# A change to a kernel

A Trainium2 kernel in Tile. Each change is traced through the code before it is run; then its result is given, and at the end why.

## The inputs

From the reference program:

~~~python
D_MODEL = 1024
BATCH = 1
SEQ = 256
DEPTH = 2
GRID_W = 64
CTX_LEN = 256
HG_HEADS = 8
HG_DK = 128
HG_DV = 128
HG_WIDTH = HG_HEADS * HG_DK
HG_CHUNK = 32
AT_HEADS = 8
AT_KV_HEADS = 2
AT_HEAD_DIM = 128
AT_GROUP = AT_HEADS // AT_KV_HEADS
AT_WIDTH = AT_HEADS * AT_HEAD_DIM
AT_KV_WIDTH = AT_KV_HEADS * AT_HEAD_DIM
AT_BLOCK = 128
ROPE_THETA = 10000.0
MB_INNER = 2 * D_MODEL
MB_HEAD_DIM = 64
MB_HEADS = MB_INNER // MB_HEAD_DIM
MB_STATE = 128
MB_GROUPS = 4
MB_HEADS_PER_GROUP = MB_HEADS // MB_GROUPS
MB_CONV = 5
MB_CHUNK = 128
MB_BC_WIDTH = MB_GROUPS * MB_STATE
MB_CONV_DIM = MB_INNER + 2 * MB_BC_WIDTH
FFN_HIDDEN = ((8 * D_MODEL + 3 * 256 - 1) // (3 * 256)) * 256
IN_SIZES = (HG_WIDTH,) * 5 + (AT_WIDTH, AT_KV_WIDTH, AT_KV_WIDTH) + (MB_INNER, MB_CONV_DIM, 2 * MB_HEADS) + (3 * D_MODEL,)
IN_WIDTH = sum(IN_SIZES)
IN_SPLITS = tuple(int(s) for s in np.cumsum(IN_SIZES)[:-1])
DN_ALPHA = (2 * DEPTH) ** 0.25
DN_BETA = (8 * DEPTH) ** -0.25
~~~

The reference program's inputs, by name, type and shape:

~~~text
x: float32 [1, 256, 1024]
c: float32 [1, 1024]
ctx: float32 [1, 256, 1024]
c_ctx: float32 [1024]
w_mod: float32 [2, 1024, 6144]
b_mod: float32 [2, 6144]
w_in: float32 [2, 1024, 14912]
hg_lb: float32 [2, 2, 1024]
hg_gnorm: float32 [2, 128]
at_qnorm: float32 [2, 128]
at_knorm: float32 [2, 128]
mb_conv_w: float32 [2, 5, 3072]
mb_conv_b: float32 [2, 3072]
mb_dt_bias: float32 [2, 2, 32]
mb_a_log: float32 [2, 2, 32]
mb_d: float32 [2, 32]
mb_norm: float32 [2, 2048]
w_br_hg: float32 [2, 1024, 1024]
w_br_at: float32 [2, 1024, 1024]
w_br_mb: float32 [2, 2048, 1024]
w_out: float32 [2, 1024, 1024]
ln1_g: float32 [2, 1024]
ln1_b: float32 [2, 1024]
w_ffn_in: float32 [2, 1024, 5632]
w_ffn_out: float32 [2, 2816, 1024]
ln2_g: float32 [2, 1024]
ln2_b: float32 [2, 1024]
~~~

## The kernel

This version passes the check below. Parts that the changes do not touch are left out, as marked.

~~~python
import math
from contextlib import ExitStack
import concourse.bass as bass
import concourse.tile as tile
from concourse import mybir
F32 = mybir.dt.float32
F32R = mybir.dt.float32r
I32 = mybir.dt.int32
AF = mybir.ActivationFunctionType
ALU = mybir.AluOpType
AX = mybir.AxisListType.X
P = 128
DM = 1024
ND = 8
# ... lines 15 to 19 left out
T = SEQ + CTX
ALPHA = (2 * DEPTH) ** 0.25
FFN = 2816
# ... lines 23 to 28 left out
O_MZ, O_MX, O_DT, O_GT = 6656, 8704, 11776, 11840
O_MB, O_MC = O_MX + 2048, O_MX + 2560
# ... lines 31 to 34 left out
def vw(ap, off, dims):
    return bass.AP(ap.tensor, ap.offset + off, [list(ap.ap[0])] + [list(d) for d in dims])
# ... lines 37 to 47 left out
    live = [a, b]
# ... lines 49 to 56 left out
class Weave:
    def __init__(self):
        self.side, self.n = iter(()), 0
    def __call__(self, main, side, nm, ns, lead=0, lag=0):
        side, n, j = chain(self.side, side), self.n + ns, 0
        for i, _ in enumerate(main):
# ... lines 63 to 69 left out
class Weights:
    def __init__(self, net, raw, hl, ahead, split_ahead):
        self.net, self.nc = net, net.nc
        self.raw, self.hl = raw, hl
# ... lines 74 to 77 left out
    def add(self, key, parts, split=True):
        self.specs.append((key, parts, split))
    def _load(self, i):
        parts = self.specs[i][1]
        t = self.raw.tile([P, 1024], F32, tag="raw", name="wraw")
# ... lines 83 to 90 left out
    def _split(self, i):
# ... lines 92 to 94 left out
        hi = self.hl.tile([P, 1024], F32R, tag="wh", name="wh")
        lo = self.hl.tile([P, 1024], F32R, tag="wl", name="wl")
# ... lines 97 to 99 left out
    def take(self, key):
        i = self.pos
        assert self.specs[i][0] == key, (self.specs[i][0], key)
        self.pos += 1
        while self.loaded < min(len(self.specs), i + 1 + self.ahead):
            self._load(self.loaded)
            self.loaded += 1
        while self.splitted < min(len(self.specs), i + 1 + self.split_ahead):
            self._split(self.splitted)
            self.splitted += 1
        if self.specs[i][2]:
            return self.st.pop(i)
        return self.rt.pop(i)[1]
class Net:
    def __init__(self, tc, io, ctx, dbg=None):
        self.tc, self.nc, self.io = tc, tc.nc, io
# ... lines 116 to 119 left out
        self.wraw = pool("wraw", bufs=4)
        self.whl = pool("whl", bufs=3)
        self.wp = pool("wp", bufs=1)
        self.dp = pool("dp", bufs=1, space=bass.MemoryType.DRAM)
        self.psg = pool("psg", bufs=3, space=bass.MemoryType.PSUM)
# ... lines 125 to 130 left out
    def a(self, dt=F32, name="a"):
        return self.wp.tile([P, 512], dt, tag="a", name=name, bufs=self.n_a)
# ... lines 133 to 141 left out
    def pg(self):
        return self.psg.tile([P, 512], F32, tag="g", name="g")
    def ps(self, name="s"):
        return self.pss.tile([P, 512], F32, tag="s", name=name)
    def act(self, out, in_, f, **k):
        return self.nc.scalar.activation(out, in_, f, **k)
    def tt(self, out, a, b, op):
        return self.nc.vector.tensor_tensor(out=out, in0=a, in1=b, op=op)
# ... lines 150 to 161 left out
        if self.dbgs is not None and name in self.dbgs:
# ... lines 163 to 174 left out
    def setup(self):
        nc, io, cp = self.nc, self.io, self.cp
        c = self.s(16)
        nc.sync.dma_start(out=c, in_=io["cc"])
# ... lines 179 to 192 left out
        for l in range(DEPTH):
            v = cp.tile([P, NV], F32, name=f"vec{l}")
            nc.gpsimd.dma_start(out=v, in_=io["pack"][l])
# ... lines 196 to 201 left out
        nc.gpsimd.dma_start(out=self.ident, in_=io["k_ident"])
        self.neg = cp.tile([P, 2, P], F32, name="neg")
        nc.gpsimd.dma_start(out=self.neg, in_=io["k_neg"])
        self.hmask = cp.tile([P, 6, 32], F32, name="hmask")
        nc.gpsimd.dma_start(out=self.hmask, in_=io["k_hmask"])
    def par(self, l, o, n=1):
        return self.vec[l][:, o:o + n]
    def lower_bounds(self):
        h = self.s(32)
        self.nc.gpsimd.dma_start(out=h, in_=self.io["lb"])
# ... lines 212 to 214 left out
    def mod_spec(self, l, j, c):
        w = self.io["w_mod"][l][256 * c:256 * c + 256, 512 * j:512 * j + 512]
        self.w.add(("mod", l, j, c), [w.rearrange("(k p) c -> p k c", p=P)], False)
    def mod_step(self, l, j, c):
        if c == 0:
            self.mps = self.ps("mod")
        raw = self.w.take(("mod", l, j, c))
# ... lines 222 to 233 left out
        return self.lay[l]["mod"][:, 8 * i:8 * i + 8, :]
    def plan_tick(self):
        if self.tick_plan < len(self.ticks):
            self.mod_spec(*self.ticks[self.tick_plan])
            self.tick_plan += 1
    def tick(self):
        if self.tick_run < self.tick_plan:
            self.mod_step(*self.ticks[self.tick_run])
            self.tick_run += 1
    HALF = ((0, 256, 1), (256, 512, 0))
    def many(self, n, dt=F32, name="m"):
        return [self.a(dt, name) for _ in range(n)]
    def load_x(self, d0, d1):
        for d in range(d0, d1):
            t = self.a(name="xin")
            self.nc.scalar.dma_start(out=t, in_=self.io["xt"][:, d, :])
            self.xa[d] = t
    def new_h(self):
        self.hh, self.hl = self.many(ND, F32R, "hh"), self.many(ND, F32R, "hl")
    def modulate_first(self, d0, d1):
        sc = self.s(16)[:, 0:2 * (d1 - d0)].rearrange("p (d v) -> p d v", v=2)
        self.ts(sc, self.mod(0, 1)[:, d0:d1], 1.0, ALU.add)
        for d in range(d0, d1):
            h = self.a(name="h")
            for t0, t1, v in self.HALF:
                self.ts(h[:, t0:t1], self.xa[d][:, t0:t1], sc[:, d - d0, v:v + 1], ALU.mult,
                        self.mod(0, 0)[:, d, v:v + 1], ALU.add)
            self.split(self.hh[d], self.hl[d], h)
    def spill_x(self, q0):
        self.xd = self.dp.tile([P, ND, T], F32, name="xd")
        for d in range(ND):
            self.nc.gpsimd.dma_start(out=self.xd[:, d, q0:T], in_=self.xa[d][:, q0:T])
    def reload_x(self, l, q0):
        self.xa = self.many(ND, name="xa")
        for d in range(ND):
            x = self.xa[d][:, q0:T]
            self.nc.gpsimd.dma_start(out=x, in_=(self.xd if l else self.io["xt"])[:, d, q0:T])
            if l == 0:
                self.act(x, x, AF.Copy, scale=ALPHA)
    def mm3(self, out, xh, xl, yh, yl, first, last):
        self.mm(out, xh, yh, first, False)
        self.mm(out, xh, yl, False, False)
# ... lines 276 to 295 stand in the diff
        t = self.b_raw(F32, "rawp")
        for m in range(2):
            for j in self.raw_parts(ln):
                ps = self.pg()
                for k in range(ND):
                    a, b = (z[:, k % 4, P * m:P * m + P] for z in w[k // 4])
                    o = RAW * j
                    self.mm3(ps[:, 0:RAW], a, b, ln["raw"][k][:, o:o + RAW], ln["raw"][k][:, 2 * RAW + o:3 * RAW + o],
                             k == 0, k == ND - 1)
                o = RAW * (2 * m + j)
                e = out[m][j] = t[:, o:o + RAW]
                self.act(e, ps[:, 0:RAW], AF.Copy)
        self.tick()
        return out
    def raw_parts(self, ln):
        return (0, 1) if ln["q0"] == 0 else (1,)
    def raw_end(self, ln, e, j):
        mul, add = ln["rows"]
        z = e[:, 0:256]
        o = 256 * j - ln["q0"]
        self.tt(z, z, mul[:, o:o + 256], ALU.mult)
        self.stt(z, add[:, o:o + 256], e[:, 256:257], z, ALU.mult, ALU.add)
        return z, e[:, 257:258]
    def raw_split(self, ln):
        if ln["ga"] is None:
            return
        for d in range(len(ln["raw"]), len(ln["r"]) if len(ln["r"]) >= self.PIVOT else 0):
            z = self.b_raw()
            ln["raw"].append(z)
            g2 = self.modf[:, 0]
            for j in self.raw_parts(ln):
                x = ln["r"][d][:, 256 * j:256 * j + 256]
                hi, lo = (z[:, o:o + 256] for o in (RAW * j, 2 * RAW + RAW * j))
                g = g2[:, 2 * d + 1 - j:2 * d + 2 - j]
                self.act(hi, x, AF.Copy, scale=g)
                self.stt(lo, x, g, hi, ALU.mult, ALU.subtract)
            gh, gl = ln["gb"]
            self.act(vw(z, 256, [[RAW, 2], [1, 2]]), gh[:, 4 * d:4 * d + 4].rearrange("p (j i) -> p j i", i=2), AF.Copy)
            self.nc.vector.tensor_copy(vw(z, 2 * RAW + 256, [[RAW, 2], [1, 2]]),
                                       gl[:, 4 * d:4 * d + 4].rearrange("p (j i) -> p j i", i=2))
    def unit_t(self, key, js):
        out = {j: self.pg() for j in js}
        for h in range(0, ND, 4):
            wh, wl = self.w.take((key, h))
            for j in js:
                for tt in (0, 1):
                    t0 = 256 * j + P * tt
                    for k in range(h, h + 4):
                        self.mm3(out[j][:, 256 * tt:256 * tt + 256], self.hh[k][:, t0:t0 + P], self.hl[k][:, t0:t0 + P],
                                 wh[:, k - h], wl[:, k - h], tt + k == 0, tt + k == ND)
        self.tick()
        return out
    def acc(self, out, pairs):
        n = len(pairs)
        for i, (l, r) in enumerate(pairs):
            self.mm(out, l, r, i == 0, i == n - 1)
    def hgrn_plan(self, l, p):
        w = self.io["w_in"][l]
        for n, o in (("hi", O_HI), ("hq", O_HQ), ("hff", O_HFF), ("hfb", O_HFB), ("hg", O_HG)):
            self.plan_w((n, l, p), w, [(o + 256 * p, 256)])
    def hgrn_in(self, l, p, wc, st):
# ... lines 357 to 359 left out
        ps = self.unit_t(("hi", l, p), (0, 1))
# ... lines 361 to 365 left out
        ps = self.unit_f(("hq", l, p), [(q0, T)] * 2)
# ... lines 367 to 374 left out
        for dr, n in enumerate(("hff", "hfb")):
            ps = self.unit_f((n, l, p), [(0, T)] * 2)
# ... lines 377 to 386 left out
        ps = self.unit_t(("hg", l, p), (0, 1) if wc else (1,))
# ... lines 388 to 393 left out
    def hgrn_head(self, l, st, m, wc, oh, ol):
# ... lines 395 to 399 left out
        tiles = range(b0 // P, 4)
# ... lines 401 to 420 left out
        def blocks(dst, o, rhs, kk):
            for j, tt in enumerate(tiles):
# ... lines 423 to 432 left out
        ps = self.ps("small")
# ... lines 434 to 450 left out
        for h in (32, 64):
            for j, tt in enumerate(tiles):
# ... lines 453 to 465 left out
        ps = self.ps("far")
        for j, tt in enumerate(tiles):
            s, t, i = P * tt, P * (tt ^ 1), tt % 2
            self.mm(ps[:, P * j:P * j + P], K[:, T * i + s:T * i + s + P], Q[:, T * (1 - i) + t:T * (1 - i) + t + P])
        grow(128)
        off = self.a(name="off")
        self.act(off[:, 0:P * ntl], ps[:, 0:P * ntl], AF.Copy)
        yield
        ps = self.ps("cross")
        for s in range(2):
            for dr in range(2):
                self.mm(ps[:, SEQ * s:SEQ * s + SEQ], K[:, T * dr + P * s:T * dr + P * s + P],
                        Q[:, T * (1 - dr) + CTX:T * (1 - dr) + T], dr == 0, dr == 1)
        crs = self.a(name="crs")
        self.act(crs, ps, AF.Copy)
        yield
        po = self.ps("o")
        for j, tt in enumerate(tiles):
            pr = [(att[:, P * j:P * j + P], v[tt]), (off[:, P * (j ^ 1):P * (j ^ 1) + P], v[tt ^ 1])]
            if tt >= 2:
                pr += [(crs[:, SEQ * s + P * (tt - 2):SEQ * s + P * (tt - 2) + P], v[s]) for s in range(2)]
            self.acc(po[:, P * j:P * j + P], pr)
        yield
        sq = self.a(name="sq")
        n = P * ntl
        self.act(sq[:, 0:n], po[:, 0:n], AF.Square)
        r = self.s(4)[:, 0:ntl]
        self.nc.vector.tensor_reduce(out=r, in_=vw(sq, 0, [[P, ntl], [1, P]]), op=ALU.add, axis=AX)
        self.ts(r, r, 1.0 / P, ALU.mult, RMS_EPS, ALU.add)
        self.rsqrt(r, ntl)
        og = sq
        for j, tt in enumerate(tiles):
            g = st["g"][tt // 2][:, 256 * (tt % 2) + P * m:256 * (tt % 2) + P * m + P]
            self.stt(og[:, P * j:P * j + P], po[:, P * j:P * j + P], r[:, j:j + 1], g, ALU.mult, ALU.mult)
        ps = self.ps("oT")
        for j in range(ntl):
            self.tr(ps[:, P * j:P * j + P], og[:, P * j:P * j + P])
        gn = self.par(l, V_GN)
        self.act(oh[:, b0:T], ps[:, 0:n], AF.Copy, scale=gn)
        self.stt(ol[:, b0:T], ps[:, 0:n], gn, oh[:, b0:T], ALU.mult, ALU.subtract)
        yield
    def ssd_dt_plan(self, l):
        self.w.add(("dt", l), [self.io["w_in"][l][:, O_DT:O_DT + 64].rearrange("(k p) c -> p k c", p=P)])
    def ssd_dt(self, l):
# ... lines 510 to 516 stand in the diff
        self.ts(lay["a"], lay["a"], -1.0, ALU.mult)
        x, m, y, r, z, p = (self.a(name=n)[:, 0:N] for n in ("dx", "dm", "dy", "dr", "dz", "dp"))
        for sg in range(2):
            self.ts(x[R * sg:R * sg + R], ps[0:R, N * sg:N * sg + N], self.par(l, V_DTB)[0:R], ALU.add)
        self.ts(m, x, 0.0, ALU.max)
        self.act(y, x, AF.Abs)
        self.act(y, y, AF.Exp, scale=-1.0)
        self.ts(r, y, 2.0, ALU.add)
        nc.vector.reciprocal(out=r, in_=r)
        self.tt(z, y, r, ALU.mult)
        self.tt(z, z, z, ALU.mult)
        self.ts(p, z, 1.0 / 15.0, ALU.mult)
        for c in (13, 11, 9, 7, 5, 3):
            self.stt(p, p, 1.0 / c, z, ALU.add, ALU.mult)
        self.ts(r, r, 2.0, ALU.mult)
        self.stt(r, p, 1.0, r, ALU.add, ALU.mult)
        dt = z
        self.tt(dt, y, r, ALU.mult)
        self.tt(dt, dt, m, ALU.add)
        self.act(y, m, AF.Exp, scale=-1.0)
        self.tt(y, y, r, ALU.mult)
        self.tt(y, y, m, ALU.add)
        self.act(y, y, AF.Ln)
        ln = r
        self.stt(ln, x, 0.0, y, ALU.min, ALU.add)
        da, one, s = p, m, x
        self.ts(da, dt, lay["a"], ALU.mult)
        nc.vector.memset(one, 1.0)
        for sg in range(2):
            f, b = slice(R * sg, R * sg + 32), slice(R * sg + 32, R * sg + R)
            nc.vector.tensor_tensor_scan(out=s[f], data0=one[f], data1=da[f], initial=0.0, op0=ALU.mult, op1=ALU.add)
            rv = lambda t: vw(t[b], N - 1, [[-1, N]])
            nc.vector.tensor_tensor_scan(out=rv(s), data0=one[b], data1=rv(da), initial=0.0, op0=ALU.mult, op1=ALU.add)
        sd = self.dp.tile([R, T + SEQ], F32, name=f"sd{l}")
        for sg in range(2):
            nc.gpsimd.dma_start(out=sd[:, N * sg:N * sg + N], in_=s[R * sg:R * sg + R])
        es = one
        self.act(es[R:P], s[R:P], AF.Exp)
        nc.gpsimd.dma_start(out=sd[:, T:T + SEQ], in_=es[R:P])
        pt = y
        self.tt(pt, ln, s, ALU.subtract)
        we = z
        self.ts(we[0:32], pt[0:32], s[0:32, N - 1:N], ALU.add)
        self.ts(we[32:R], pt[32:R], s[32:R, 0:1], ALU.add)
        self.last = self.act(we[0:R], we[0:R], AF.Exp)
        ps = self.ps("dtT")
        for j in range(2):
            self.tr(ps[:, P * j:P * j + P], pt[:, P * j:P * j + P])
            self.tr(ps[:, N + R * j:N + R * j + R], we[0:R, P * j:P * j + P])
        tk = self.cp.tile([P, 6, R], F32, tag="tk", name="tk")
        nc.vector.tensor_copy(vw(tk, 0, [[R, 2], [2 * R, 2], [1, R]]), vw(ps, 0, [[P, 2], [R, 2], [1, R]]))
        nc.vector.tensor_copy(vw(tk, 4 * R, [[1, 2 * R]]), ps[:, N:N + 2 * R])
        return sd, tk
    def ssd_plan_x(self, l, g):
# ... lines 571 to 581 stand in the diff
    def evac(self, ps, t0):
        r = self.a(name="craw")
        self.act(r[:, t0:T], ps[:, 0:T - t0], AF.Copy)
        return r
    def conv(self, l, r, n, t0):
        ns = (T - t0) // 256
        u = self.a(name="u")
        cw = vw(self.vec[l], V_CW, [[24, 5], [1, 24]])
        self.act(u[:, t0:T], r[:, t0:T], AF.Identity, scale=cw[:, 2, n:n + 1], bias=self.vec[l][:, V_CB + n:V_CB + n + 1])
        for j in (0, 1, 3, 4):
            d = j - 2
            w = [[256, ns], [1, 256 - abs(d)]]
            o = vw(u, t0 + max(0, -d), w)
            self.stt(o, vw(r, t0 + max(0, d), w), cw[:, j, n:n + 1], o, ALU.mult, ALU.add)
        return u
    def ssd_in(self, l, g, wc, st, early=None):
        q0 = 0 if wc else CTX
        st["x"] = []
        if early:
            ln, raws, more = early
            ps = self.unit_f(("bc", l, g), [(0, T), (q0, T)])
            bc = [self.evac(ps[0], 0), self.evac(ps[1], q0)]
            run(more)
            rs = [self.many(2, name="craw") for _ in range(2)]
            for i in range(2):
                for m, j, e in self.tiles(raws[i]):
                    z, bias = self.raw_end(ln, e, j)
                    self.act(rs[i][m][:, 256 * j:256 * j + 256], z, AF.Identity, bias=bias)
            for i in range(2):
# ... lines 611 to 617 stand in the diff
            bc = None
        st["B"] = self.conv(l, bc[0] if bc else self.evac(ps[0], 0), 16 + g, 0)
        st["C"] = self.conv(l, bc[1] if bc else self.evac(ps[1], q0), 20 + g, q0)
        st["raw"] = [u[:, t0:T] for u, t0 in [(x, 0) for x in st["x"]] + [(st["B"], 0), (st["C"], q0)]]
        yield
    def silus(self, tiles):
        for u in tiles:
            with self.tc.issue_after(self.last.ins):
                self.last = self.act(u, u, AF.Silu)
        yield
    def ssd_z(self, l, g, wc, zs):
        q0 = 0 if wc else CTX
        for i in range(2):
            ps = self.unit_f(("mz", l, g, i), [(q0, T)] * 2)
            for m in range(2):
                z = self.a(name="z")
                self.act(z[:, q0:T], ps[m][:, 0:T - q0], AF.Copy)
                zs.append(z)
            yield
    def ssd_scan(self, l, g, st, dts, wc, ys):
        nc, lay = self.nc, self.lay[l]
        sd, tk = dts
        ts = T + SEQ
        q0 = 0 if wc else CTX
        segs = (0, 1) if wc else (1,)
        s0, ns = segs[0], len(segs)
        xt, bt = [self.b(name="xt") for _ in range(2)], self.a(name="bt")
        xs = lambda tt, o, n: xt[tt // 2][:, 512 * (tt % 2) + o:512 * (tt % 2) + o + n]
        for tt in range(4):
            ps = self.ps("xtok")
            for i in range(4):
                self.tr(ps[:, P * i:P * i + P], st["x"][i][:, P * tt:P * tt + P])
            self.act(xs(tt, 0, 512), ps, AF.Copy)
            yield
        ps = self.ps("Btok")
        for tt in range(4):
            self.tr(ps[:, P * tt:P * tt + P], st["B"][:, P * tt:P * tt + P])
        self.act(bt, ps, AF.Copy)
        yield
        cb = self.b(name="cb")
        for sg in segs:
            ps = self.ps("cb")
# ... lines 660 to 759 left out
        p2 = self.ps("csum3")
        for j in range(nt):
            self.mm(p2[:, 2 * j:2 * j + 2], c[:, P * j:P * j + P], self.cmb[:, 0:2])
        r = self.s(4)[:, 0:nt]
        self.ts(r, vw(p2, 0, [[2, nt]]), scale * DM, ALU.mult, eps, ALU.add)
        self.rsqrt(r, nt)
        return self.spread(r, nt)
    def attn_plan(self, l, names):
        for n, i in names:
            o = {"ak": O_AK, "av": O_AV, "aq": O_AQ}[n] + 256 * i
            self.plan_w((n, l, i), self.io["w_in"][l], [(o, 256)])
    def rms_tok(self, ps, scale):
        sq = self.a(name="sq")
        self.act(sq, ps, AF.Square)
        r = self.s(4)
        self.nc.vector.tensor_reduce(out=r, in_=vw(sq, 0, [[P, 4], [1, P]]), op=ALU.add, axis=AX)
        self.ts(r, r, 1.0 / (P * scale * scale), ALU.mult, RMS_EPS / (scale * scale), ALU.add)
        self.rsqrt(r, 4)
        return r
    def rotate(self, l, key, src, dst, lat):
        lay = self.lay[l]
        if not lat:
            self.tt(vw(dst, 0, [[P, 4], [1, P]]), vw(src, 0, [[P, 4], [1, P]]), vw(lay[key + "n"], 0, [[0, 4], [1, P]]), ALU.mult)
            return
        t = self.a(name="rot")
        tab = lay[key + "r"]
        for j in range(2):
            o = 256 * j
            self.tt(vw(dst, o, [[P, 2], [1, P]]), vw(src, o, [[P, 2], [1, P]]), vw(tab, P * j, [[0, 2], [1, P]]), ALU.mult)
            self.tt(vw(t, o, [[P, 2], [2, 64], [1, 2]]), vw(src, o + 1, [[P, 2], [2, 64], [-1, 2]]),
                    vw(tab, 256 + P * j, [[0, 2], [2, 64], [1, 2]]), ALU.mult)
        self.tt(dst, dst, t, ALU.add)
    def attn_tables(self, l):
        nc, io, e = self.nc, self.io, self.lay[l]
        rp, gn, tb = self.a(name="ropes"), self.a(name="qkn"), self.b(name="rtab")
        nc.gpsimd.dma_start(out=rp, in_=io["k_rope"].rearrange("p a b c -> p (a b c)"))
        for i, (key, name) in enumerate((("q", "at_qnorm"), ("k", "at_knorm"))):
            w = e[key + "n"] = gn[:, P * i:P * i + P]
            nc.gpsimd.dma_start(out=w, in_=io[name][l:l + 1, :].to_broadcast([P, P]))
            r = e[key + "r"] = tb[:, 512 * i:512 * i + 512]
            self.tt(vw(r, 0, [[P, 2], [1, P]]), vw(rp, 0, [[P, 2], [1, P]]), vw(w, 0, [[0, 2], [1, P]]), ALU.mult)
            for j in range(2):
# ... lines 802 to 817 stand in the diff
            for tt in range(4):
                o = 256 * (tt % 2) + P * h
                self.tr(pt[:, P * tt:P * tt + P], rows[tt // 2][:, o:o + P])
            self.act(self.kT[h], pt, AF.Copy)
        yield
        ps = self.unit_t(("av", l, 0), (0, 1))
        vt = self.b(name="vt")
        self.vt = [vt[:, 0:512], vt[:, 512:1024]]
        for j in range(2):
            self.act(self.vt[j], ps[j], AF.Copy)
        yield
    def attn_q(self, l, i, wc, st):
        ps = self.unit_t(("aq", l, i), (0, 1) if wc else (1,))
        qr = self.b(name="qr")
        qs, rs = [qr[:, 0:512], qr[:, 512:1024]], [None, None]
        for j in ps:
            rs[j] = self.rms_tok(ps[j], QSCALE)
            self.rotate(l, "q", ps[j], qs[j], j == 1)
        st[i] = (qs, rs)
        yield
    def attn_head(self, l, h, q, wc, oh, ol):
        nc = self.nc
        qs, rs = q
        kh = h // 4
        b0 = 0 if wc else CTX
        kT = self.kT[kh]
        v = [self.vt[s // 2][:, 256 * (s % 2) + P * kh:256 * (s % 2) + P * kh + P] for s in range(4)]
        qT = self.a(name="qT")
        ps = self.ps("qT")
        for tt in range(b0 // P, 4):
            o = 256 * (tt % 2) + P * (h % 2)
            self.tr(ps[:, P * tt:P * tt + P], qs[tt // 2][:, o:o + P])
        self.act(qT[:, b0:T], ps[:, b0:T], AF.Copy)
        yield
        def soft(ps, o, n, tt, p):
            r = rs[tt // 2][:, 2 * (tt % 2) + h % 2:2 * (tt % 2) + h % 2 + 1]
            m = self.s(3)
            nc.vector.tensor_reduce(out=m[:, 0:1], in_=ps[:, o:o + n], op=ALU.max, axis=AX)
            self.stt(m[:, 1:2], m[:, 0:1], -1.0, r, ALU.mult, ALU.mult)
            self.act(p[:, o:o + n], ps[:, o:o + n], AF.Exp, scale=r, bias=m[:, 1:2], accum_out=m[:, 2:3])
            nc.vector.reciprocal(out=m[:, 2:3], in_=m[:, 2:3])
            self.ts(p[:, o:o + n], p[:, o:o + n], m[:, 2:3], ALU.mult)
# ... lines 860 to 876 left out
        for tt in (2, 3):
# ... lines 878 to 898 left out
    def partial_plan(self, key, w, r0, kt):
        for c in range(4):
            self.plan_w(key + (c,), w[P * r0:P * (r0 + kt), :], [(256 * c, 256)], kt)
    def partial(self, key, o, dst, first, q0):
        for c in range(4):
            if callable(o):
                o = o()
            if not dst:
                dst += self.many(ND, name="acc")
            kt = len(o[0])
            ps = self.unit_f(key + (c,), [(q0, T)] * 2, o, kt)
# ... lines 910 to 917 left out
    def gates_plan(self, l, br, cs=range(4)):
        for c in cs:
            self.plan_w(("gt", l, br, c), self.io["w_in"][l], [(O_GT + DM * br + 256 * c, 256)])
    def dram(self, name):
        return self.dp.tile([P, ND, T], F32, name=name)
    def gate_first(self, l, acc, q0):
        n = T - q0
        self.yd = self.dram(f"ym{l}")
        for c in range(4):
            ps = self.unit_f(("gt", l, 2, c), [(q0, T)] * 2)
# ... lines 928 to 935 left out
    def gates(self, l, br, q0, cs=range(4), f=AF.Sigmoid):
        n = T - q0
        for c in cs:
            ps = self.unit_f(("gt", l, br, c), [(q0, T)] * 2)
# ... lines 940 to 957 left out
    def branch_plan(self, key, w):
        for c in range(4):
            self.plan_w(key + (c,), w, [(256 * c, 256)])
    def branch(self, l, br, key, o, q0, out=None):
# ... lines 962 to 965 left out
        for c in range(4):
# ... lines 967 to 972 left out
            ps = self.unit_f(key + (c,), [(q0, T)] * 2, o)
# ... lines 974 to 983 left out
    def resid(self, l, i, src, d, r, x, q0):
        for t0, t1, v in self.HALF:
            if t0 >= q0:
                self.stt(r[:, t0:t1], src[:, t0 - q0:t1 - q0], self.mod(l, i)[:, d, v:v + 1],
                         x[:, t0:t1], ALU.mult, ALU.add)
    def out_plan(self, l):
        for c in range(4):
            self.plan_w(("wo", l, c), self.io["w_out"][l], [(256 * c, 256)])
    def out_proj(self, l, y, q0):
        ln = self.ln_begin(q0, self.xa, (l, V_L1G, V_L1B, (l, 3)))
        for c in range(4):
            ps = self.unit_f(("wo", l, c), [(q0, T)] * 2, y)
# ... lines 996 to 1006 left out
    def ln_add(self, ln, r):
# ... lines 1008 to 1012 left out
        if len(rs) == np:
            pv = self.a(name="pivot")[:, 0:n]
            self.act(pv, self.colmean([t[:, q0:T] for t in rs * (4 // np)], n), AF.Copy, scale=ND / 4.0)
# ... lines 1016 to 1026 left out
    def ln_stats(self, ln):
# ... lines 1028 to 1033 left out
        for i, c in enumerate((c1, c2)):
# ... lines 1035 to 1049 left out
    def spread(self, x, nt):
# ... lines 1051 to 1054 left out
        ps = self.ps("spread")
        for i, z in enumerate((hi, lo)):
# ... lines 1057 to 1060 left out
    def gains(self, ln, l, ig, ib, nxt):
        v = self.vec[l]
        g, b = v[:, ig:ig + ND], v[:, ib:ib + ND]
# ... lines 1064 to 1074 left out
        hl = ln["gb"] = [self.cp.tile([P, 32], F32R, tag=n, name=n) for n in ("gbh", "gbl")]
        for i, z in enumerate((g2, b2)):
            self.nc.vector.tensor_copy(vw(gb, i, [[4, 8], [2, 2]]), vw(z, 1, [[2, 8], [-1, 2]]))
        self.split(*hl, gb)
    def post_norm(self, ln, raws):
        q0, r = ln["q0"], ln["r"]
        g2, b2 = self.modf[:, 0], self.modf[:, 1]
        mul, add = self.ln_end(ln)
        out = [self.unit_raw(key, ln) for key in raws]
        self.new_h()
        for d in range(ND):
# ... lines 1086 to 1089 left out
            for t0, t1, vv in self.HALF:
                if t0 >= q0:
                    j = 2 * d + vv
                    self.act(h[:, t0:t1], r[d][:, t0:t1], AF.Identity, scale=g2[:, j:j + 1], bias=b2[:, j:j + 1])
            self.split(self.hh[d][:, q0:T], self.hl[d][:, q0:T], h[:, q0:T])
        return out
    def new_x(self, ln, q0):
        for d in range(ND):
# ... lines 1098 to 1103 left out
    def ffn_plan(self, l):
        def group(gi):
            f0, n = self.GROUPS[gi]
            for i in range(n // 2):
                for o in (0, FFN):
                    self.plan_w(("fi", l, gi, i, o), self.io["w_ffn_in"][l], [(o + P * (f0 + 2 * i), 256)])
        group(0)
        for gi in range(len(self.GROUPS)):
            if gi + 1 < len(self.GROUPS):
                group(gi + 1)
            self.partial_plan(("fo", l, gi), self.io["w_ffn_out"][l], *self.GROUPS[gi])
    def ffn(self, l, q0, ln):
# ... lines 1116 to 1119 left out
        def group(gi):
            f0, nt = self.GROUPS[gi]
            oh, ol = self.many(nt, F32R, "oh"), self.many(nt, F32R, "ol")
            for i in range(nt // 2):
                gs = self.many(2, name="fg")
                key = ("fi", l, gi, i, 0)
                if key in raws:
                    for m, j, e in self.tiles(raws[key]):
# ... lines 1128 to 1130 left out
                else:
                    ps = self.unit_f(key, [(q0, T)] * 2)
                    for m in range(2):
                        self.act(gs[m][:, 0:n], ps[m][:, 0:n], AF.Silu)
                key = ("fi", l, gi, i, FFN)
                if key in raws:
                    for m, j, e in self.tiles(raws[key]):
# ... lines 1138 to 1140 left out
                else:
                    ps = self.unit_f(key, [(q0, T)] * 2)
# ... lines 1143 to 1145 left out
                    self.split(oh[2 * i + m][:, q0:T], ol[2 * i + m][:, q0:T], gs[m][:, 0:n])
            return oh, ol
        cur = group(0)
        ng = len(self.GROUPS)
        acc = self.many(ND, name="facc")
        for gi in range(ng):
            nxt = group(gi + 1) if gi + 1 < ng else None
            if gi == 0:
                self.new_x(norm, q0)
            if gi + 1 < ng:
                run(self.partial(("fo", l, gi), cur, acc, gi == 0, q0))
                cur = nxt
        if l + 1 == DEPTH:
            self.finish_tables(l)
        ln = self.ln_begin(q0, acc, (l, V_L2G, V_L2B, (l + 1, 0)) if l + 1 < DEPTH else None)
        for d in range(ND):
            self.resid(l, 5, acc[d][:, q0:T], d, acc[d], self.xa[d], q0)
        for c in range(4):
            ps = self.unit_f(("fo", l, ng - 1, c), [(q0, T)] * 2, cur, len(cur[0]))
            for d in (2 * c, 2 * c + 1):
                self.resid(l, 5, ps[d % 2], d, acc[d], acc[d], q0)
                self.ln_add(ln, acc[d])
        return ln
    def finish_tables(self, l):
        g = self.vec[l][:, V_L2G:V_L2G + ND]
        self.dg, self.gr, self.br = (self.b(name=n) for n in ("dg", "gr", "br"))
        self.tt(vw(self.dg, 0, [[P, ND], [1, P]]), vw(self.ident, 0, [[0, ND], [1, P]]), vw(g, 0, [[1, ND], [0, P]]), ALU.mult)
        for i, z in enumerate((self.gr, self.br)):
            self.nc.gpsimd.dma_start(out=z, in_=self.io["ln_out"][i:i + 1, :].to_broadcast([P, DM]))
        self.ts(self.gr, self.gr, -1.0 / (32.0 * DM), ALU.mult)
    def finish(self, ln, out):
        _, v, c1 = self.ln_stats(ln)
        tiles = [(j, h) for h in range(2) for j in range(2)]
        ps = {t: self.pg() if i < 3 else self.ps("fin") for i, t in enumerate(tiles)}
        for j, h in tiles:
            for d in range(4 * h, 4 * h + 4):
                self.mm(ps[j, h][:, P * (d % 4):P * (d % 4) + P], ln["r"][d][:, CTX + P * j:CTX + P * j + P],
                        self.dg[:, P * d:P * d + P], d % 4 == 0, False)
        o = [self.b(name="out") for _ in range(2)]
        for j, h in tiles:
            c = slice(512 * h, 512 * h + 512)
            self.mm(ps[j, h], c1[:, P * j:P * j + P], self.gr[:, c], False, True)
# ... lines 1188 to 1196 stand in the diff
            pm = lambda g: self.partial_plan(("brm", l, g), io["w_br_mb"][l], 4 * g, 4)
            self.ssd_plan_x(l, 0)
            def early(g):
                for br, c in self.early(l, g):
                    self.gates_plan(l, br, (c,))
            early(-1)
            late = lambda br, cs=range(4): self.gates_plan(l, br, [c for c in cs if (br, c) not in self.early(l)])
            for g in range(3):
                self.ssd_plan_x(l, g + 1)
                early(g)
                if g > 0:
                    pm(g - 1)
                self.ssd_plan_z(l, g)
            self.ssd_plan_z(l, 3)
            early(3)
            pm(2)
            self.hgrn_plan(l, 0)
            self.hgrn_plan(l, 1)
            pm(3)
            self.hgrn_plan(l, 2)
            self.gates_plan(l, 2)
            self.hgrn_plan(l, 3)
            late(0)
            self.attn_plan(l, [("ak", 0), ("av", 0)])
            late(1, (0, 1))
            self.attn_plan(l, [("aq", 0), ("aq", 1), ("aq", 2)])
            self.branch_plan(("brh", l), io["w_br_hg"][l])
            self.attn_plan(l, [("aq", 3)])
            late(1, (2, 3))
            self.branch_plan(("bra", l), io["w_br_at"][l])
            self.out_plan(l)
            self.ffn_plan(l)
    def run(self, out):
        self.setup()
        self.plan()
        self.xa = [None] * ND
        self.new_h()
        for i in range(2):
            for j in (i, 2 + i):
                for c in range(4):
# ... lines 1237 to 1242 stand in the diff
    def layer(self, l, wc, out, ln):
        q0 = 0 if wc else CTX
        st = [{} for _ in range(4)]
        zs, ys = [[] for _ in range(4)], [[] for _ in range(4)]
        om, oa, hst, ho, aq = {}, {}, [{} for _ in range(4)], {}, {}
        pair = lambda: (self.many(4, F32R, "oh"), self.many(4, F32R, "ol"))
        hin = lambda p: self.hgrn_in(l, p, wc, hst[p])
        acc = []
        def heads(p):
            if p % 2 == 0:
                ho[p // 2] = pair()
            oh, ol = ho[p // 2]
            i = 2 * (p % 2)
            yield from stagger(*(self.hgrn_head(l, hst[p], m, wc, oh[i + m], ol[i + m]) for m in range(2)), 6)
        def att(i):
            if i % 2 == 0:
                oa[i // 2] = pair()
            o = oa[i // 2]
            j = 2 * (i % 2)
            yield from stagger(*(self.attn_head(l, 2 * i + m, aq[i], wc, o[0][j + m], o[1][j + m]) for m in range(2)), 3)
        pm = lambda g: self.partial(("brm", l, g), lambda: om[g], acc, g == 0, q0)
        whole = lambda o: lambda: tuple(o[0][i] + o[1][i] for i in range(2))
        aq_in = lambda i: self.attn_q(l, i, wc, aq)
        self.gd = [self.dram(f"gd{l}{br}") for br in range(2)]
        scan = lambda g: self.ssd_scan(l, g, st[g], dts, wc, ys[g])
        sout = lambda g: self.ssd_out(l, g, ys[g], zs[g], wc, om)
        es = self.early(l)
        early = lambda g: chain(*(self.gates(l, br, q0, (c,), AF.Copy) for br, c in self.early(l, g)))
        late = lambda br, cs=range(4): self.gates(l, br, q0, [c for c in cs if (br, c) not in es])
        on = lambda br: self.gates_on(br, q0, [c for c in range(4) if (br, c) in es])
        zraw = lambda g: [z[:, q0:T] for z in zs[g]]
        sil = lambda g: self.silus((zraw(g - 1) if g else []) + st[g]["raw"])
        ne = lambda g: len(self.early(l, g))
        if ln:
            keys = [("mx", l, 0, i) for i in range(2)]
            raws = self.post_norm(ln, keys)
            dts = self.ssd_dt(l)
            run(self.ssd_in(l, 0, wc, st[0], (ln, raws, early(-1))))
            self.new_x(ln, q0)
            self.spill_x(q0)
        else:
            dts = self.ssd_dt(l)
            run(self.ssd_in(l, 0, wc, st[0]))
        for g in range(3):
            main = chain(self.ssd_in(l, g + 1, wc, st[g + 1]), early(g), pm(g - 1) if g else (),
                         self.ssd_z(l, g, wc, zs[g]))
            side = chain(sil(g), sout(g - 1) if g else (), scan(g))
            self.weave(main, side, ((10 if g else 5) if wc else (9 if g else 5)) + 2 * ne(g), 26 if g else 22, 0, LAGS[0])
        if l > 0:
            self.lower_bounds()
        self.weave(chain(self.ssd_z(l, 3, wc, zs[3]), early(3), pm(2), hin(0)), chain(sil(3), sout(2), scan(3), lazy(lambda: self.silus(zraw(3))), sout(3)),
# ... lines 1294 to 1299 stand in the diff
        self.weave(chain(aq_in(3), late(1, (2, 3))), chain(att(2), att(3)), 1 + sum((1, c) not in es for c in (2, 3)), 32)
        yo = self.many(ND, F32R, "yh"), self.many(ND, F32R, "yl")
        run(self.branch(l, 1, ("bra", l), whole(oa), q0, yo))
        self.reload_x(l, q0)
        ln = self.out_proj(l, yo, q0)
        ln = self.ffn(l, q0, ln)
        if not wc:
            self.finish(ln, out)
        return ln
def consts():
    import numpy as np
    ident = np.eye(P, dtype=np.float32)
    s, t = np.arange(32)[:, None], np.arange(32)[None, :]
    m = [s == t]
    for h in (1, 2, 4, 8, 16):
        m.append((s // (2 * h) == t // (2 * h)) & (s // h != t // h))
    hmask = np.tile(np.stack(m, 1).astype(np.float32), (4, 1, 1))
    s, t = np.arange(P)[:, None], np.arange(P)[None, :]
    neg = np.stack([np.where(s <= t, 0.0, -1e30), np.where(s >= t, 0.0, -1e30)], 1).astype(np.float32)
    pos = np.arange(SEQ)
    n = 32
    freq = (10000.0 ** (-np.arange(n, dtype=np.float32) / n)).astype(np.float32)
    ang = np.concatenate([(pos // 64).astype(np.float32)[:, None] * freq, (pos % 64).astype(np.float32)[:, None] * freq], 1)
    cos, sin = np.cos(ang).astype(np.float32), np.sin(ang).astype(np.float32)
    c2 = np.repeat(cos, 2, axis=1)
    s2 = np.repeat(sin, 2, axis=1) * np.tile(np.array([-1.0, 1.0], np.float32), 64)
    rope = np.stack([c2.reshape(2, P, P), s2.reshape(2, P, P)], 0).transpose(2, 0, 1, 3)
    return {"k_ident": ident, "k_hmask": np.ascontiguousarray(hmask), "k_neg": np.ascontiguousarray(neg),
            "k_rope": np.ascontiguousarray(rope.astype(np.float32))}
def pack(inputs):
    import numpy as np
    z = {n: np.asarray(v) for n, v in inputs.items()}
    cols = lambda v: v.reshape(v.shape[0], -1, P).transpose(0, 2, 1)
    rows = lambda v: np.concatenate([v.reshape(DEPTH, -1, 1)] * 2, axis=1)
    vec = [cols(z[n]) for n in ("b_mod", "mb_conv_b", "mb_norm", "ln1_g", "ln1_b", "ln2_g", "ln2_b", "mb_conv_w")]
    vec.append(np.repeat(z["mb_d"].reshape(DEPTH, 16, 2), 64, axis=2).transpose(0, 2, 1))
    vec += [cols(z["hg_gnorm"]), rows(z["mb_dt_bias"]), rows(z["mb_a_log"])]
    a = {n: z[n] for n in ("w_mod", "w_in", "w_br_hg", "w_br_at", "w_br_mb", "w_out", "w_ffn_in", "w_ffn_out",
                           "at_qnorm", "at_knorm")}
    a["pack"] = np.concatenate(vec, axis=2)
    a["lb"] = z["hg_lb"].reshape(-1, P).T
    a["cc"] = np.stack([z["c"][0].reshape(ND, P).T, z["c_ctx"].reshape(ND, P).T], axis=2).reshape(P, 2 * ND)
    a["ln_out"] = np.stack([z["ln2_g"][-1], z["ln2_b"][-1]])
    a["xt"] = np.concatenate([z["ctx"][0], z["x"][0]], axis=0).T.reshape(ND, P, T).transpose(1, 0, 2)
    a.update(consts())
    return {n: np.ascontiguousarray(v) for n, v in a.items()}
def kernel(**inputs):
# ... lines 1347 to 1350 left out
    arrays, io = {}, {}
    for n, v in pack(inputs).items():
        arrays[f"in_{n}"] = v
        io[n] = nc.dram_tensor(f"in_{n}", v.shape, mybir.dt.from_np(v.dtype), kind="ExternalInput").ap()
    out = nc.dram_tensor("out", (SEQ, DM), F32, kind="ExternalOutput").ap()
    with tile.TileContext(nc) as tc:
        with ExitStack() as ctx:
            Net(tc, io, ctx).run(out)
# ... lines 1359 to 1361 left out
~~~

## The check

Each version is built for the chip and then run in the instruction-level simulator with its race detector on. The run must end, and the outputs must be finite and agree with the reference within bounds. A version can fail by a data race, a semaphore race, a deadlock, NaN or inf, wrong values, a read of memory that it has not written, or a refusal by the build. The simulator fills memory that was never written with NaN and refuses most reads of bytes that still belong to an earlier tile. Tile gives a tile its slot at its first write; tiles of one tag take their slots in the order in which the code first writes them, while other ready work may be reordered; a deadlock over slots is found when the kernel is built.

## Change 1, to the kernel above

~~~diff
--- before.py
+++ after.py
@@ -276,20 +276,28 @@
         self.mm(out, xl, yh, False, last)
     def plan_w(self, key, w, cols, kt=ND):
         for h in range(0, kt, 4):
-            n = min(4, kt - h)
-            self.w.add((key, h), [w[P * h:P * (h + n), c:c + m].rearrange("(k p) c -> p k c", p=P) for c, m in cols])
+            self.plan_rows(key, w, cols, h, min(4, kt - h))
         self.plan_tick()
+    def plan_rows(self, key, w, cols, h, n=4):
+        self.w.add((key, h), [w[P * h:P * (h + n), c:c + m].rearrange("(k p) c -> p k c", p=P) for c, m in cols])
     def unit_f(self, key, rng, x=None, kt=ND):
         xh, xl = x or (self.hh, self.hl)
         out = [self.pg() for _ in rng]
         for h in range(0, kt, 4):
-            wh, wl = self.w.take((key, h))
-            for m, (t0, t1) in enumerate(rng):
-                for k in range(h, min(h + 4, kt)):
-                    a, b = (z[:, k - h, P * m:P * m + P] for z in (wh, wl))
-                    self.mm3(out[m][:, 0:t1 - t0], a, b, xh[k][:, t0:t1], xl[k][:, t0:t1], k == 0, k == kt - 1)
+            self.unit_rows(out, key, rng, xh, xl, kt, h)
         self.tick()
         return out
+    def unit_rows(self, out, key, rng, xh, xl, kt, h):
+        wh, wl = self.w.take((key, h))
+        for m, (t0, t1) in enumerate(rng):
+            for k in range(h, min(h + 4, kt)):
+                a, b = (z[:, k - h, P * m:P * m + P] for z in (wh, wl))
+                self.mm3(out[m][:, 0:t1 - t0], a, b, xh[k][:, t0:t1], xl[k][:, t0:t1], k == 0, k == kt - 1)
+    def first_units(self, h):
+        if h == 0:
+            self.firsts = [[self.pg(), self.pg()], [self.pg(), self.ps("g")]]
+        for i, out in enumerate(self.firsts):
+            self.unit_rows(out, ("mx", 0, 0, i), [(0, T)] * 2, self.hh, self.hl, ND, h)
     def unit_raw(self, key, ln):
         w = [self.w.take((key, h)) for h in (0, 4)]
         out = [{}, {}]
@@ -510,7 +518,7 @@
         nc, lay = self.nc, self.lay[l]
         R, N = 64, SEQ
         wh, wl = self.w.take(("dt", l))
-        ps = self.pg()
+        ps = self.ps("dt")
         for k in range(ND):
             self.mm3(ps[0:R, :], wh[:, k], wl[:, k], self.hh[k], self.hl[k], k == 0, k == ND - 1)
         self.act(lay["a"], self.par(l, V_AL), AF.Exp)
@@ -571,11 +579,15 @@
         w = self.io["w_in"][l]
         if g == 0 and l == 0:
             self.ssd_dt_plan(l)
-        for i in range(2):
+            self.first_plan(4)
+        for i in range(2) if g + l > 0 else ():
             self.plan_w(("mx", l, g, i), w, [(O_MX + 512 * g + 256 * i, 256)])
         if g == 0 and l > 0:
             self.ssd_dt_plan(l)
         self.plan_w(("bc", l, g), w, [(O_MB + P * g, P), (O_MC + P * g, P)])
+    def first_plan(self, h):
+        for i in range(2):
+            self.plan_rows(("mx", 0, 0, i), self.io["w_in"][0], [(O_MX + 256 * i, 256)], h)
     def ssd_plan_z(self, l, g):
         for i in range(2):
             self.plan_w(("mz", l, g, i), self.io["w_in"][l], [(O_MZ + 512 * g + 256 * i, 256)])
@@ -611,7 +623,9 @@
                 st["x"] += [self.conv(l, rs[i][m], 4 * g + 2 * i + m, 0) for m in range(2)]
         else:
             for i in range(2):
-                ps = self.unit_f(("mx", l, g, i), [(0, T)] * 2)
+                if g + l == 0 and i == 0:
+                    self.first_units(4)
+                ps = self.unit_f(("mx", l, g, i), [(0, T)] * 2) if g + l > 0 else self.firsts[i]
                 st["x"] += [self.conv(l, self.evac(ps[m], 0), 4 * g + 2 * i + m, 0) for m in range(2)]
                 yield
             ps = self.unit_f(("bc", l, g), [(0, T), (q0, T)])
@@ -802,16 +816,16 @@
                 self.tt(vw(r, 256 + j * P, [[2, 64], [1, 2]]), vw(rp, 256 + j * P, [[2, 64], [1, 2]]),
                         vw(w, 1, [[2, 64], [-1, 2]]), ALU.mult)
     def attn_kv(self, l):
-        self.attn_tables(l)
         ps = self.unit_t(("ak", l, 0), (0, 1))
         kT = self.b(name="kT")
         self.kT = [kT[:, 0:512], kT[:, 512:1024]]
         rows = []
         for j in range(2):
             r = self.rms_tok(ps[j], 1.0)
-            kn, k = self.a(name="kn"), self.a(name="k")
-            self.tt(vw(kn, 0, [[P, 4], [1, P]]), vw(ps[j], 0, [[P, 4], [1, P]]), vw(r, 0, [[1, 4], [0, P]]), ALU.mult)
-            self.rotate(l, "k", kn, k, j == 1)
+            k = self.a(name="k")
+            self.rotate(l, "k", ps[j], k, j == 1)
+            kv = vw(k, 0, [[P, 4], [1, P]])
+            self.tt(kv, kv, vw(r, 0, [[1, 4], [0, P]]), ALU.mult)
             rows.append(k)
         for h in range(2):
             pt = self.ps("kT")
@@ -1188,9 +1202,12 @@
             self.stt(o[j][:, c], ps[j, h], v[:, j:j + 1], self.br[:, c], ALU.mult, ALU.add)
             (self.nc.scalar if j else self.nc.sync).dma_start(out=out[P * j:P * j + P, c], in_=o[j][:, c])
     def plan(self):
-        for j in (0, 2, 1, 3):
-            for c in range(4):
-                self.mod_spec(0, j, c)
+        for i in range(2):
+            for j in (i, 2 + i):
+                for c in range(4):
+                    self.mod_spec(0, j, c)
+            if i == 0:
+                self.first_plan(0)
         self.ticks = [(0, j, c) for j in range(4, 12) for c in range(4)] + [(1, j, c) for j in range(12) for c in range(4)]
         io = self.io
         for l in range(DEPTH):
@@ -1237,6 +1254,8 @@
                     self.mod_step(0, j, c)
             self.load_x(4 * i, 4 * i + 4)
             self.modulate_first(4 * i, 4 * i + 4)
+            if i == 0:
+                self.first_units(0)
         ln = None
         for l in range(DEPTH):
             ln = self.layer(l, l + 1 < DEPTH, out, ln)
@@ -1294,6 +1313,7 @@
               8 + 2 * ne(3), 27, 0, LAGS[1])
         self.weave(chain(hin(1), pm(3)), heads(0), 9, 26, 0, LAGS[2])
         self.weave(chain(hin(2), self.gate_first(l, acc, q0)), heads(1), 9, 26, 0, LAGS[3])
+        self.attn_tables(l)
         self.weave(chain(hin(3), late(0), on(0)), heads(2), 9, 26, 0, LAGS[4])
         self.weave(chain(self.attn_kv(l), late(1, (0, 1)), on(1), aq_in(0), aq_in(1)), heads(3), 4 + sum((1, c) in es or c < 2 for c in range(4)), 26, 0, LAGS[5])
         self.weave(chain(aq_in(2), self.branch(l, 0, ("brh", l), whole(ho), q0)), chain(att(0), att(1)), 5, 32, 0, LAGS[6])
~~~

### Trace

1. The hunks, in order.
- `plan_w`/`unit_f` are split into `plan_rows`/`unit_rows`. New `first_units(h)` takes three `pg` tiles (tag "g", `psg`, `bufs=3`) and one `ps("g")` tile (tag "s", pool `pss`).
- `ssd_dt`: the accumulator moves from `pg()` to `ps("dt")`, tag "s".
- `ssd_plan_x`: for g=l=0, `first_plan(4)` replaces the two `plan_w` calls, and two `plan_tick` calls go with them.
- `ssd_in`: for g+l=0, `first_units(4)` runs and `self.firsts[i]` is evacuated.
- `attn_kv`: `attn_tables` leaves; `rotate` reads `ps[j]` directly; the scale `r` is applied afterwards in place on `k`; tile `kn` is gone.
- `plan`: `first_plan(0)` sits between the two groups of mod specs.
- `run`: `first_units(0)` after `modulate_first(0, 4)`.
- `layer`: `attn_tables(l)` is called one weave earlier; it writes `rp`, `gn` (tag "a") and `tb` (a `b` tile).

2. Does the weight order still satisfy `assert self.specs[i][0] == key`? Plan: mod j=0,2 (8 specs), (mx000,0), (mx001,0), mod j=1,3, ("dt",0), (mx000,4), (mx001,4), bc. Run: i=0 takes mod 0,2, then `first_units(0)` takes `(("mx",0,0,i),0)` for i=0,1; i=1 takes mod 1,3; `ssd_dt(0)` takes dt; `first_units(4)` takes h=4 twice; `unit_f(("bc",0,0))` follows. Ticks: `unit_rows` holds no `self.tick()` and `plan_rows` no `plan_tick()`, so two are removed on each side. The first tick spec, mod (0,4,0), is now planned after bc and taken after bc. The sequences match key for key.

3. Do the 80 ticks, now two units later, miss a deadline? Units in layer 0: group 0 input gives 1 (bc). Weave g=0: 3 + 2 = 5; g=1 and g=2: 3 + 4 + 2 = 9 each; total 24. The next weave gives mz 2, pm(2) 4, hin(0) 5: 35. Then 9, 9 and hin(3) 5: 58. The eight gate units of branches 0 and 1, ak, av, four aq, brh 4 and bra 4 add 22: 80 before `out_proj`. Layer 0's mods (ticks 1 to 32, chunks j=4 to 11) have their first printed read in `resid` and `ln_begin(..., (l, 3))` in `out_proj`; layer 1's shift and scale, chunks j=0 to 3, are ticks 33 to 48 and are named at the end of `ffn(0)` as `(l + 1, 0)`. All 80 ticks have run by then.

4. Are the operands of `first_units(0)` written? It uses k=0..3, `self.hh[k]`, `self.hl[k]`. `modulate_first(0, 4)` writes them through `self.split(self.hh[d], self.hl[d], h)` for d=0..3, reading `mod(0,1)[:, 0:4]` and `mod(0,0)[:, d]`: columns 0 to 511 (j=0) and 1024 to 1535 (j=2), both done at i=0. `first_units(4)` reads k=4..7, written at i=1.

5. Accumulation flags. Each of the four tiles is [128, 512] fp32, 2 KiB, a whole bank. `k == 0` sets first at h=0, `k == kt - 1` (kt=8) sets last at h=4, k=7. Between them run mod matmuls and the dt matmuls, each with its own first flag. The Trainium skill, page "PSUM — Partial Sum Buffer", states that such a flag clears the written-bits only in the bank holding that output. The four tiles stay live until evacuated, so the mod and dt tiles lie in other banks and the partial sums survive.

6. Slots of tag "g". From `first_units(0)` all three are held until `evac` in `ssd_in`. Does any `pg()` tile get written in that window? Printed code in the window: `mod_step` uses `self.ps("mod")`, `modulate_first` uses none, and `ssd_dt` now reads `ps = self.ps("dt")`. With the old `pg()` there, a fourth "g" write would have waited for an evacuation that needs `first_units(4)`; the hunk removes that. Afterwards bc takes two "g" slots, freed by `evac(firsts[0][0])` and `evac(firsts[0][1])`, which depend only on earlier matmuls.

7. Slots of tag "s". `firsts[1][1]` holds one through the window. First-write order: mod j=0, mod j=2, firsts[1][1], mod j=1, mod j=3, dt, dtT. The mod tiles run one at a time (`if c == 0: self.mps = ...`). The dt tile's last reader is `self.ts(x[...], ps[0:R, ...], ...)`, ahead of the chain that yields `pt` and `we`, so it is free before `dtT` is written. The peak need in the window is two slots. The `bufs` of `pss` is in left-out lines; `psg` takes 3 of 8 banks. In `hgrn_head`, `po` is read up to the `og` writes and two heads are staggered, with `self.mps` open in a tick's four-unit span: `c == 0` to c=3 spans four units, during which heads allocate "s" tiles. The printed code therefore already needs more than one slot, and two suffice here.

8. Weight slots `whl` (`bufs=3`). The mx pairs for h=0 are split ahead among unsplit mod specs; their readers need mod j=0,2, which use only raw tiles. At most two pairs are live there, plus dt later. dt is split at the earliest `split_ahead` takes before its own; by then the h=0 readers depend on nothing later in the order. Raw tiles are released by the split or the mod matmul, each depending on earlier specs only, so no cycle forms.

9. `attn_kv` algebra. The layout of `ps[j]` is four blocks of 128 columns: token tile tt, head h at 256·tt + 128·h. `r` holds one value per block. `rotate` is linear and mixes only neighbouring pairs inside a block (`[2, 64], [-1, 2]` from `o + 1`: elements 1,0,3,2,…,127,126), so scaling after equals scaling before up to rounding. Highest offset: 256 + 1 + 128 + 126 = 511, in range. Each `tt` has one PSUM input and one SBUF table; the same page allows at most one PSUM tensor input on VectorE, and this meets it. The in-place multiply has identical input and output patterns. `k` is fully written in both branches: 4×128 for j=0, two halves of 256 for j=1.

10. Moved `attn_tables`. It writes `e["qn"]`, `e["kn"]`, `e["qr"]`, `e["kr"]` before the `attn_kv` weave, so `rotate` finds them. `gn` and `tb` now live one weave longer, across hin(3) and heads(2), with `acc` already consumed by `gate_first`. That costs one "a" slot and one `b` slot in that weave. Previously both were live beside heads(3) at the start of the next weave, a similar load, though without hin(3) filling `hst[3]`. `n_a`, the `b` pool size and the tile use inside `hgrn_in` are left out, so the peak cannot be summed. `rp` is released once the table products finish.

11. Weighing. No printed line gives a race, an unwritten read or a wrong value. The remaining exposure is a slot deadlock at build, from the extra held "s" tile or the longer-lived `gn` and `tb`; neither is shown by the printed lines. The riskiest new access is the accumulation left open across the mod and dt matmuls with all three "g" banks held, closed by `ps = self.ps("dt")`. The version is expected to pass.

Verdict before the run: it passes the check (chance of passing: 80 in 100).

### Result

The version passed the check.

## Why change 1 passed

A near version deadlocked:

~~~text
DeadlockException: Deadlock detected!
Tile g_456 (needed by I-457, InstMatmult from kernel.py::157) is waiting for a slot of tag 'g' (without tag= or offset=, a tile's tag is its name) of pool 'psg' (bufs=3); all of that tag's slots are held by g_262, g_263, g_264.
Tile wh_659 (needed by I-661, InstActivation from kernel.py::97) is waiting for a slot of tag 'wh' (without tag= or offset=, a tile's tag is its name) of pool 'whl' (bufs=3); all of that tag's slots are held by wh_386, wh_539, wh_569.
[cut]
~~~

From that version to this one:

~~~diff
--- before.py
+++ after.py
@@ -519,5 +519,5 @@
         R, N = 64, SEQ
         wh, wl = self.w.take(("dt", l))
-        ps = self.pg()
+        ps = self.ps("dt")
         for k in range(ND):
             self.mm3(ps[0:R, :], wh[:, k], wl[:, k], self.hh[k], self.hl[k], k == 0, k == ND - 1)
~~~

The place most likely to break is tag "g" of `psg`, which has `bufs=3`. `first_units(0)` writes three `self.pg()` tiles, so all three slots are held from then until `evac` in `ssd_in`. That evacuation reads the finished sums, so it needs `first_units(4)`.

`ssd_dt(0)` runs inside that window. The line `ps = self.ps("dt")` puts its accumulator in tag "s" of `pss`, so no fourth "g" tile is written there.

The near version kept `ps = self.pg()`. The message shows g_456, needed by the matmul I-457, waiting while g_262, g_263 and g_264 hold every slot. The two versions differ in that line alone, so the waiter is the dt accumulator and the three consecutive holders are the `pg()` tiles of `self.firsts`. By Tile's rule, tiles of one tag get slots at first write, in code order. The message also shows wh_659 waiting on wh_386, wh_539 and wh_569. That wait follows from the first: the holders are likely the dt pair and bc's two pairs, whose matmuls all need a "g" slot, and the waiter is likely a later pair split ahead. The cut message does not print the edge that closes the cycle, but the code gives one. `evac` writes `r = self.a(name="craw")`, of tag "a", which by the same rule is first written after `dx` of `ssd_dt`. The first write of `dx` reads the dt accumulator. So the evacuation waits on the accumulator, and the accumulator waits on a slot that only the evacuation frees.

In the original kernel the same `pg()` was safe, because `ssd_dt(0)` ran before any mx tile was opened. The deadlock is found at build, so it gives no program.

On a chip. No chip run of this version is shown, and a pass in the simulator leaves that open.

The trace in hindsight. Step 6 decided it: three "g" slots held, and `ps = self.ps("dt")` keeps a fourth write out of the window. Step 6 left the cycle open: it named `first_units(4)` as what the evacuation needs and missed the order of tag "a" behind `dx`. Step 9 overstated one point without effect: the closing `self.tt(dst, dst, t, ALU.add)` of `rotate` has two SBUF inputs and no PSUM input.

Step 7 rested on the left-out `bufs` of `pss`, step 8 on the left-out `ahead`, `split_ahead` and `_split`, and step 10 on the left-out `n_a` and `b` pool size. Step 3's total of 80 used unit counts from partly left-out bodies. The pass settles the slot doubts of steps 7, 8 and 10 for this build: the held "s" tile and the longer-lived `gn` and `tb` form no cycle.

To carry over. When a change opens an accumulation early and holds PSUM tiles across other work, count the held tiles against the tag's `bufs`. Then list every tile of that tag first written before the evacuation.
